# A change to a kernel

A Trainium2 kernel in raw Bass. Each change is traced through the code before it is run; then its result is given, and at the end why.

## The inputs

From the reference program:

~~~python
D_MODEL = 1024
BATCH = 1
SEQ = 256
DEPTH = 2
CHUNK = 64
N_A = DEPTH // 2
N_B = DEPTH - N_A
N_DENSE = (DEPTH + 1) // 2
N_MOE = DEPTH // 2
RET_HEADS = 8
RET_DK = D_MODEL // RET_HEADS
RET_DV = 2 * D_MODEL // RET_HEADS
RET_IN = 2 * RET_HEADS * RET_DK + 2 * RET_HEADS * RET_DV
ROPE_BASE = 10000.0
SB_HEADS = 16
SB_DH = D_MODEL // SB_HEADS
Q_BLOCK = 128
FF_DENSE = 2816
N_EXPERTS = 8
TOP_K = 2
FF_EXPERT = 3584
EPS = 1e-6
kernel_name = "yoco_retention_stickbreaking_moe_adaln"
_drawn_inputs = setup_inputs
def setup_inputs(seed: int = 0) -> dict:
    key = jax.random.key(seed)
    ks = jax.random.split(key, 24)
    D = D_MODEL
    def nrm(k, shape, fan_in, s=1.0):
        return jax.random.normal(k, shape, jnp.float32) * (s * fan_in ** -0.5)
    def gain(k, shape):
        return 1.0 + 0.02 * jax.random.normal(k, shape, jnp.float32)
    x = jax.random.normal(ks[0], (BATCH, SEQ, D), jnp.float32)
    c = jax.random.normal(ks[1], (BATCH, D), jnp.float32)
    offset = jax.random.randint(ks[2], (BATCH, 1), 0, 4096, dtype=jnp.int32)
    positions = offset + jnp.arange(SEQ, dtype=jnp.int32)[None, :]
    return {
        "x": x,
        "c": c,
        "positions": positions,
        "ada_w": nrm(ks[3], (DEPTH, D, 6 * D), D, 0.5),
        "ada_b": 0.02 * jax.random.normal(ks[4], (DEPTH, 6 * D), jnp.float32),
        "norm_mix": gain(ks[5], (DEPTH, D)),
        "norm_ff": gain(ks[6], (DEPTH, D)),
        "ret_w_in": nrm(ks[7], (N_A, D, RET_IN), D),
        "ret_gn": gain(ks[8], (N_A, RET_HEADS * RET_DV)),
        "ret_w_out": nrm(ks[9], (N_A, RET_HEADS * RET_DV, D), RET_HEADS * RET_DV),
        "kv_ada_w": nrm(ks[10], (D, 2 * D), D, 0.5),
        "kv_ada_b": 0.02 * jax.random.normal(ks[11], (2 * D,), jnp.float32),
        "kv_norm": gain(ks[12], (D,)),
        "kv_w": nrm(ks[13], (D, 2 * SB_HEADS * SB_DH), D),
        "sb_w_q": nrm(ks[14], (N_B, D, SB_HEADS * SB_DH), D),
        "sb_w_out": nrm(ks[15], (N_B, SB_HEADS * SB_DH, D), SB_HEADS * SB_DH),
        "ff_w_in": nrm(ks[16], (N_DENSE, D, 2 * FF_DENSE), D),
        "ff_w_out": nrm(ks[17], (N_DENSE, FF_DENSE, D), FF_DENSE),
        "moe_router": nrm(ks[18], (N_MOE, D, N_EXPERTS), D),
        "moe_w_in": nrm(ks[19], (N_MOE, N_EXPERTS, D, 2 * FF_EXPERT), D),
        "moe_w_out": nrm(ks[20], (N_MOE, N_EXPERTS, FF_EXPERT, D), FF_EXPERT),
        "final_norm": gain(ks[21], (D,)),
    }
def setup_inputs(seed=0):
    import zlib
    import numpy as np
    out = dict(_drawn_inputs(seed))
    spreads = {}
    factors = {'norm_mix': 5.543,
     'norm_ff': 4.844,
     'ret_gn': 8.0,
     'kv_ada_b': 6.269,
     'kv_norm': 25.569,
     'final_norm': 7.467}
    for name, (base, spread) in spreads.items():
        noise = np.random.default_rng([zlib.crc32(name.encode()), seed]).standard_normal(out[name].shape)
        drawn = base * np.exp(spread * noise) if base else spread * noise
        out[name] = __import__('jax').numpy.asarray(drawn.astype(out[name].dtype))
    for name, factor in factors.items():
        out[name] = (out[name] * factor).astype(out[name].dtype)
    return out
~~~

## The kernel

This version passes the check below. Parts that the changes do not touch are left out, as marked.

~~~python
from contextlib import ExitStack
import numpy as np
import concourse.bass as bass
from concourse import mybir
P = 128
S = 256
D = 1024
NB = S // P
KC = D // P
TW = 512
RET_HEADS, DK, DV, CHUNK = 8, 128, 256, 64
PAIRS = RET_HEADS // 2
SB_HEADS, DH = 16, 64
# ... lines 14 to 17 left out
ET = FE // TW
EPS = 1e-6
RAW, RING = 6, 3
DMA_SCRATCH = 2048
PAIR_STEPS = 5
HALF = 2048
U_RET = 0
# ... lines 25 to 32 stand in the diff
MIX0, FF0, KVM, MIX1, FF1 = 0, 24, 48, 64, 88
V_MIX, V_FF, V_KVN, V_GN, V_C = 112, 128, 144, 152, 168
def trunk(nc, x_d, c_d, pos_d, ada_w, ada_b, norm_mix, norm_ff, ret_w_in, ret_gn, ret_w_out, kv_ada_w,
          kv_ada_b, kv_norm, kv_w, sb_w_q, sb_w_out, ff_w_in, ff_w_out, router, moe_w_in, moe_w_out,
          final_norm, decay_d, freq_d, out_d):
    f32, f32r, i32, u32 = mybir.dt.float32, mybir.dt.float32r, mybir.dt.int32, mybir.dt.uint32
    ALU, ACT, AX = mybir.AluOpType, mybir.ActivationFunctionType, mybir.AxisListType
    ds = bass.ds
    ctx = ExitStack()
    with ctx:
        def sb(name, shape, dt=f32):
            return ctx.enter_context(nc.sbuf_tensor(name, shape, dt))
        def sem(name):
            return ctx.enter_context(nc.semaphore(name))
        raw = sb("raw", [P, RAW, HALF])
        w_hi = sb("w_hi", [P, RING, HALF], f32r)
        w_lo = sb("w_lo", [P, RING, HALF], f32r)
        x = sb("x", [P, NB, D])
        hT_hi = sb("hT_hi", [P, KC, S], f32r)
        hT_lo = sb("hT_lo", [P, KC, S], f32r)
        ada = sb("ada", [P, 2, HALF])
        acc = sb("acc", [P, 2, TW])
        gate_m = sb("gate_m", [P, D])
        gate_f = sb("gate_f", [P, D])
        RA = sb("RA", [P, 8192], f32r)
        FA = sb("FA", [P, 9216])
        ident = sb("ident", [P, P])
        ones = sb("ones", [P, P])
        before = sb("before", [P, P])
        after = sb("after", [P, P])
        slot_no = sb("slot_no", [P, P])
        causal = sb("causal", [P, P])
        vec = sb("vec", [P, 176])
        modc = sb("modc", [P, 112])
# ... lines 67 to 71 left out
        tsum = sb("tsum", [P, 4])
# ... lines 73 to 76 left out
        ps = ctx.enter_context(nc.psum_tensor("ps", [P, 8, 512], f32))
        def fa(off, *shape):
            n = int(np.prod(shape))
            v = FA[:, off:off + n]
            if len(shape) == 1:
                return v
            names = "abcd"[:len(shape)]
            return v.rearrange(f"p ({' '.join(names)}) -> p {' '.join(names)}", **dict(zip(names, shape)))
# ... lines 85 to 103 left out
        diag0, diag1 = fa(1024, KC, P), fa(0, KC, P)
        xn = fa(6144, NB, D)
        xn0 = fa(2048, NB, D)
        h32 = fa(6144, KC, S)
        h32_0 = fa(2048, KC, S)
        def h32_at(q):
            return h32_0 if q == 0 else h32
        f_sa = fa(0, NB, FW)
        f_g = fa(512, NB, FW)
        f_tmp = fa(1024, NB, D)
        fT_hi = ra(0, 2, S)
        fT_lo = ra(512, 2, S)
# ... lines 116 to 122 stand in the diff
        diag2 = diag3 = ada_flat[:, 3072:4096].rearrange("p (c q) -> p c q", c=KC)
# ... lines 124 to 131 stand in the diff
        y32 = fa(0, D)
        e_sa = fa(2048, TW)
        e_g = fa(2560, TW)
        ht = fa(5120, D)
        hk_hi = hT_hi[:, :, :].rearrange("p c s -> p (c s)").rearrange("p (b d) -> p b d", b=NB)
        hk_lo = hT_lo[:, :, :].rearrange("p c s -> p (c s)").rearrange("p (b d) -> p b d", b=NB)
        hg_hi = ra(0, KC, P)
# ... lines 139 to 143 left out
        y_hi = ra(3584, D)
        y_lo = ra(4608, D)
        logit, gate_e, sel, slot, oh1, oh2, mx = (fa(3072 + 16 * n, NB, NE) for n in range(7))
# ... lines 147 to 152 left out
        small_in = sem("small_in"); pos_in = sem("pos_in"); x_in = sem("x_in"); rw_in = sem("rw_in")
        fnorm_in = sem("fnorm_in"); ang_ok = sem("ang_ok"); rs_ok = sem("rs_ok")
        const_ok = sem("const_ok"); pchain = sem("pchain")
        vecT_done = sem("vecT_done"); vec_ok = sem("vec_ok"); cond_ok = sem("cond_ok")
        w_in = [sem(f"w_in{n}") for n in range(RAW)]
        hi_done = sem("hi_done"); lo_done = sem("lo_done"); w_used = sem("w_used")
        ada_in = [sem("ada_in0"), sem("ada_in1")]
        ada_step = sem("ada_step"); first_done = sem("first_done"); first_ok = sem("first_ok"); first_in = sem("first_in")
        acc_red = sem("acc_red"); mod_ok = sem("mod_ok")
        vchain = sem("vchain"); achain = sem("achain")
        decay_in = sem("decay_in")
        ss_ok = sem("ss_ok"); rt_ok = sem("rt_ok"); xn_ok = sem("xn_ok")
        xT_done = sem("xT_done"); h32a_ok = sem("h32a_ok"); h32b_ok = sem("h32b_ok"); h_hi_ok = sem("h_hi_ok"); h_ok = sem("h_ok")
        scol_ok = sem("scol_ok")
        qk_ev = sem("qk_ev"); v_ev = sem("v_ev"); gs_ok = sem("gs_ok"); roped = sem("roped")
        qkT_done = sem("qkT_done"); qkT_ev = sem("qkT_ev"); sc_done = sem("sc_done"); pt_ok = sem("pt_ok")
        pv_done = sem("pv_done"); var_ok = sem("var_ok"); sd_ok = sem("sd_ok"); r_ok = sem("r_ok")
        outT_done = sem("outT_done"); r32_ok = sem("r32_ok"); rTh_ok = sem("rTh_ok"); rTl_ok = sem("rTl_ok")
        diag_ok = sem("diag_ok"); gbc_done = sem("gbc_done"); gbc_ev = sem("gbc_ev")
# ... lines 172 to 178 stand in the diff
        rt_done = sem("rt_done"); dm_ok = sem("dm_ok"); ex_ok = sem("ex_ok")
        sel_ok = sem("sel_ok"); cnt_done = sem("cnt_done"); npass_ok = sem("npass_ok")
        hk_done = sem("hk_done"); hk_hi_ok = sem("hk_hi_ok"); hk_ok = sem("hk_ok"); yg_ok = sem("yg_ok")
        hot_ok = sem("hot_ok"); ga_done = sem("ga_done"); hgh_ok = sem("hgh_ok"); hgl_ok = sem("hgl_ok")
        hgT_done = sem("hgT_done"); ht_ok = sem("ht_ok"); yacc_ok = sem("yacc_ok")
        hotT_done = sem("hotT_done"); hotT_ok = sem("hotT_ok")
        esa_ok = sem("esa_ok"); eg_ok = sem("eg_ok"); eT_done = sem("eT_done")
        eTh_ok = sem("eTh_ok"); eTl_ok = sem("eTl_ok"); yh_ok = sem("yh_ok")
        yl_ok = sem("yl_ok"); scat_done = sem("scat_done")
        o_ok = sem("o_ok"); stored = sem("stored")
        block = ctx.enter_context(nc.Block())
        def before_half(c, m=0):
            return 2 * c + 2 * RAW * m
        @block.sync
        def _(sp):
            def free(c, m=0):
                if c >= RAW:
                    sp.wait_ge(lo_done, before_half(c - RAW + 1, m))
# ... lines 197 to 203 left out
            def load_half(c, m, w, row, col):
                free(c, m)
                sp.dma_start(slot4(c, 0, TW), cols_of(w, row, col, TW)).then_inc(w_in[c % RAW], 32)
            def load_half2(c, m, w, row, col_a, col_b):
                free(c, m)
                for n, col in enumerate((col_a, col_b)):
                    sp.dma_start(slot4(c, n * FW, FW), cols_of(w, row, col, FW)).then_inc(w_in[c % RAW], 16)
# ... lines 211 to 214 left out
            def load_ada(u, h, k=0):
                t = u if u < 3 else u + 1
                w, t0 = (ada_w[0], 0) if t < 12 else (kv_ada_w, 12) if t < 16 else (ada_w[1], 16)
                if u > 0:
                    sp.wait_ge(ada_step, 8 * (u - 1) + 4 * (h + 1) + 16 * k)
                sp.dma_start(ada[:, h, :].rearrange("p (t n) -> p t n", t=4),
                             cols_of(w, h * 4 * P, k * 2 * TW + (t - t0) * TW, TW)).then_inc(ada_in[h], 16)
            for row, src in ((0, ada_b[0]), (48, kv_ada_b), (64, ada_b[1])):
                n = src.shape[0] // P
                sp.dma_start(rows[row:row + n, 0, :], src.rearrange("(r c) -> r c", c=P)).then_inc(small_in, 16)
# ... lines 225 to 234 left out
            for h in range(2):
                sp.dma_start(ada_first[:, h, :].rearrange("p (t n) -> p t n", t=4),
                             cols_of(ada_w[0], h * 4 * P, 3 * TW, TW)).then_inc(first_in, 16)
# ... lines 238 to 246 left out
            with sp.Fori(0, PAIRS - 1) as k:
# ... lines 248 to 252 left out
                sp.wait_ge(ada_step, 26 + 16 * k)
# ... lines 254 to 286 left out
            load_ada(14, 0)
            load_in(c + 9, 0, 3, 1)
            load_ada(14, 1)
            load_rows(c + 10, 0, ff_w_out[0], 4 * P)
            with sp.Fori(0, 3) as k:
                for o in range(2):
                    load_in(c + 11 + 3 * o, k, 2 * k + (4 + o), 0)
                    load_in(c + 12 + 3 * o, k, 2 * k + (4 + o), 1)
                    load_ada(15 + o, 0, k)
                    load_rows(c + 13 + 3 * o, k, ff_w_out[0], k * 4 * P + (3 + o) * 2 * P)
                    load_ada(15 + o, 1, k)
            load_in(c + 29, 0, 10, 0)
            load_in(c + 30, 0, 10, 1)
            load_ada(21, 0)
# ... lines 301 to 315 stand in the diff
                def load_ab(c, m, e, col):
                    for ab in range(2):
                        load_tile(c + 2 * ab, m, w_ab, e * D, col + ab * FE)
                def load_out(c, m, e, row):
                    for h in range(2):
                        load_rows(c + h, m, w_dn, e * FE + (row + h * 2 * P))
                def later_tiles(e, m):
                    with sp.Fori(0, ET - 1) as k:
                        load_ab(U_MOE + 4, m + k, e, k * TW + TW)
                        load_out(U_MOE + 8, m + k, e, k * TW)
                load_ab(U_MOE, m_pass, 0, 0)
# ... lines 327 to 339 left out
            sp.dma_start(fnorm, final_norm.rearrange("(a d) -> a d", a=1).to_broadcast([P, D])).then_inc(fnorm_in, 16)
# ... lines 341 to 345 left out
        def _(pool):
# ... lines 347 to 359 left out
            def diagonal(g, dg, col, tiles):
                pool.wait_ge(mod_ok, tiles)
# ... lines 362 to 364 left out
            def rope(i):
                cs, sn = (t[:, :, :].unsqueeze(2).to_broadcast([P, NB, 4, DK // 2]) for t in (cos, sin))
                src = qk.rearrange("p b (g r f) -> p b g r f", g=4, r=2)
                dst = qkr.rearrange("p b (g r f) -> p b g r f", g=4, r=2)
# ... lines 369 to 398 left out
        def _(pe):
            def passes(out, a_hi, a_lo, b_hi, b_lo, first, last):
                pe.matmul(out, a_hi, b_hi, start=first, stop=False)
                pe.matmul(out, a_hi, b_lo, start=False, stop=False)
                return pe.matmul(out, a_lo, b_hi, start=False, stop=last)
            def landed(c, m, q):
                pe.wait_ge(lo_done, before_half(c, m) + (q + 1))
            def by_rows(c, m, a_hi, a_lo, kc0, blocks, bank0, first, last_one):
                s = c % RING
                for t in range(2):
                    landed(c, m, t)
                    for b in range(blocks):
                        tok = slice(b * P, (b + 1) * P)
                        for n in range(2):
                            cols = slice(t * D + n * TW, t * D + (n + 1) * TW)
# ... lines 414 to 416 left out
            def reduce_ada(u, bank, k=0):
                pe.wait_ge(ada_step, 8 * (u + 1) + 16 * k)
                for c in range(4):
                    last = pe.transpose(ps[:, bank, c * P:(c + 1) * P], acc[:, u % 2, c * P:(c + 1) * P], ident[:, :])
                last.then_inc(acc_red, 1)
# ... lines 422 to 429 left out
            def broadcast_gate(g, dg, bank):
                pe.wait_ge(diag_ok, g + 1)
                for n in range(2):
                    last = pe.matmul(ps[:, bank + n, :], ones[:, :],
                                     dg[:, 4 * n:4 * n + 4, :].rearrange("p c q -> p (c q)"), start=True, stop=True)
                last.then_inc(gbc_done, 1)
# ... lines 436 to 443 left out
            for c in range(4):
                for kc in range(KC):
                    cols = slice(kc % 4 * TW + c * P, kc % 4 * TW + (c + 1) * P)
# ... lines 447 to 459 left out
            def tile(c, m, banks, q=None, a_hi=hT_hi, a_lo=hT_lo):
                for h in range(2):
                    s = (c + h) % RING
                    for t in range(4):
                        if t % 2 == 0:
                            if q is not None:
                                pe.wait_ge(h_ok, 4 * q + 2 * h + t // 2 + 1)
                            landed(c + h, m, t // 2)
                        kc = 4 * h + t
                        cols = slice(t * TW, (t + 1) * TW)
                        for b, bank in enumerate(banks):
                            tok = slice(b * P, (b + 1) * P)
                            last = passes(ps[:, bank, :], a_hi[:, kc, tok], a_lo[:, kc, tok],
                                          w_hi[:, s, cols], w_lo[:, s, cols], kc == 0, kc == KC - 1)
                        if t % 2:
                            last.then_inc(w_used, 1)
            def mix(i):
                pe.wait_ge(pt_ok, i + 1)
                pe.wait_ge(v_ev, i + 1)
                for hd in range(2):
                    vc = slice(hd * DV, (hd + 1) * DV)
# ... lines 481 to 522 left out
            for m in range(8):
# ... lines 524 to 528 left out
                if m == 1:
                    pe.wait_ge(mod_ok, 2 * PAIRS + 2)
                    mix(PAIRS - 1)
                    reduce_ada(10, 6)
                if m == 3:
                    pe.wait_ge(mod_ok, 11)
# ... lines 535 to 539 left out
                if m == 5:
                    pe.wait_ge(gbc_ev, 1)
# ... lines 542 to 544 left out
            pe.wait_ge(x_ok, 2)
# ... lines 546 to 565 left out
            pe.wait_ge(h_ok, 8)
            ff_T(0)
            def ff_two(i, m):
                for o in range(2):
                    c = U_FF + 2 + 3 * o
                    ff_in(c, m, 2 * i + (1 + o))
                    pe.wait_ge(mod_ok, 2 * i + (13 + o))
                    reduce_ada(13 + o, 3, i)
                    ff_out(c + 2, m, 2 * i + o, isinstance(i, int) and o == 0, False)
                    ff_T(2 * i + (1 + o))
            ff_two(0, 0)
            with pe.Fori(0, 4) as k:
                ff_two(k + 1, k + 1)
            ff_out(U_FF + 32, 0, FT - 1, False, True)
            pe.wait_ge(mod_ok, 23)
# ... lines 581 to 624 stand in the diff
            def tails(c):
# ... lines 626 to 679 stand in the diff
            pe.wait_ge(h32b_ok, 10)
            for b in range(NB):
                for c in range(KC):
                    last = pe.transpose(ps[:, 2 * b + c // 4, (c % 4) * P:(c % 4 + 1) * P],
                                        h32[:, c, b * P:(b + 1) * P], ident[:, :])
            last.then_inc(hk_done, 1)
            pe.wait_ge(rw_in, 16)
            for b in range(NB):
                for kc in range(KC):
                    last = pe.matmul(ps[:, 4, b * NE:(b + 1) * NE], h32[:, kc, b * P:(b + 1) * P], rw[:, kc, :],
                                     start=kc == 0, stop=kc == KC - 1)
# ... lines 691 to 697 left out
            def up(c, m, bank):
                for h in range(2):
                    s = (c + h) % RING
                    for t in range(4):
                        if t % 2 == 0:
                            landed(c + h, m, t // 2)
                        kc, cols = 4 * h + t, slice(t * TW, (t + 1) * TW)
                        last = passes(ps[:, bank, :], hg_hi[:, kc, :], hg_lo[:, kc, :], w_hi[:, s, cols],
                                      w_lo[:, s, cols], kc == 0, kc == KC - 1)
                        if t % 2:
                            last.then_inc(w_used, 1)
# ... lines 709 to 717 left out
            def gather(ne):
                pe.wait_ge(hot_ok, ne + 1)
                for n in range(2):
                    cols = slice(n * TW, (n + 1) * TW)
# ... lines 722 to 736 left out
            def scatter(ne):
                pe.wait_ge(yl_ok, ne + 1)
                pe.wait_ge(hotT_ok, ne + 1)
                for b in range(NB):
                    for n in range(2):
                        o, cols = ps[:, 6 - 2 * b + n, :], slice(n * TW, (n + 1) * TW)
# ... lines 743 to 745 left out
            def step(j, me, ne, more=True):
# ... lines 747 to 790 left out
        def _(act):
            steps = Chain(act, achain)
            def split_quarters(c, m, first, end):
                for n in range(first, end):
                    cn, cols = c + n // 2, slice(n % 2 * HALF // 2, (n % 2 + 1) * HALF // 2)
                    if n == first or n % 2 == 0:
                        act.wait_ge(w_in[cn % RAW], 32 * (cn // RAW + 1) + 32 * m)
                    if cn >= RING:
                        act.wait_ge(w_used, before_half(cn - RING, m) + (n % 2 + 1))
                    act.activation(w_hi[:, cn % RING, cols], raw[:, cn % RAW, cols], ACT.Copy).then_inc(hi_done, 1)
            def split(c, m=0):
                split_quarters(c, m, 0, 2)
# ... lines 803 to 816 left out
            def modulate(q, n, shift, hT_free, dst=hT_hi):
                def bank(i):
# ... lines 819 to 841 left out
            def gate_out(g, tile, bank):
                act.wait_ge(gbc_done, g + 1)
                act.activation(tile[:, :].rearrange("p (n q) -> p n q", n=2), ps[:, bank:bank + 2, :],
                               ACT.Copy).then_inc(gbc_ev, 1)
# ... lines 846 to 865 left out
            def pair_of_heads(i, m):
# ... lines 867 to 880 left out
                act.wait_ge(w_used, before_half(4, m))
                act.activation(v_t, ps[:, 2:4, :], ACT.Copy).then_inc(v_ev, 1)
# ... lines 883 to 893 left out
                act.wait_ge(w_used, before_half(6, m))
# ... lines 895 to 913 left out
            def ff_act(j, c, m):
                act.wait_ge(w_used, before_half(c, m))
# ... lines 916 to 918 left out
            def ff_high(j):
                act.wait_ge(fT_done, j + 1)
                act.activation(fT_hi.rearrange("p c s -> p (c s)"), ps[:, 2, :], ACT.Copy).then_inc(fTh_ok, 1)
# ... lines 922 to 927 left out
                    c, j = U_FF + 2 + 3 * o, 2 * k + (1 + o)
                    split_quarters(c, k, 5, 8)
                    ff_act(j, c + 2, k)
                    split_quarters(c, k, 8, 11)
                    ff_high(j)
            split_quarters(U_KV + 1, 0, 1, 4)
# ... lines 934 to 978 stand in the diff
                act.wait_ge(u_ok, c + 1)
# ... lines 980 to 1006 stand in the diff
            act.activation(hk_hi.rearrange("p b (n q) -> p (b n) q", n=2), ps[:, 0:4, :], ACT.Copy)\
               .then_inc(hk_hi_ok, 1)
            split(U_MOE + 2)
            act.wait_ge(dm_ok, 1)
            act.activation(stat[:, 34:36], stat[:, 32:34], ACT.Exp).then_inc(ex_ok, 1)
            def tile_silu(n, c, m):
                act.wait_ge(w_used, before_half(c, m))
                act.activation(e_sa, ps[:, 0, :], ACT.Silu).then_inc(esa_ok, 1)
            def tile_high(n):
                act.wait_ge(eT_done, n + 1)
                act.activation(eT_hi.rearrange("p c s -> p (c s)"), ps[:, 2, :], ACT.Copy).then_inc(eTh_ok, 1)
            def gathered_out(ne):
                act.wait_ge(ga_done, ne + 1)
                act.activation(ht.rearrange("p (n q) -> p n q", n=2), ps[:, 6:8, :], ACT.Copy).then_inc(ht_ok, 1)
# ... lines 1021 to 1024 left out
            def y_high(ne):
                act.wait_ge(yg_ok, ne + 1)
                act.activation(y_hi, y32, ACT.Copy).then_inc(yh_ok, 1)
            def step(j, me, ne, more=True):
# ... lines 1029 to 1041 left out
                if j == 2:
                    act.wait_ge(hotT_done, ne + 1)
                    act.activation(hotT, ps[:, 3, 0:S], ACT.Copy).then_inc(hotT_ok, 1)
# ... lines 1045 to 1074 left out
        def _(dve):
            steps = Chain(dve, vchain)
            v = nc.vector
            def split_quarters(c, m, first, end):
                for n in range(first, end):
                    cn, cols = c + n // 2, slice(n % 2 * HALF // 2, (n % 2 + 1) * HALF // 2)
                    dve.wait_ge(hi_done, before_half(cn, m) + (n % 2 + 1))
                    v.tensor_tensor(w_lo[:, cn % RING, cols], raw[:, cn % RAW, cols],
                                    w_hi[:, cn % RING, cols].bitcast(f32), ALU.subtract).then_inc(lo_done, 1)
            def split(c, m=0):
                split_quarters(c, m, 0, 2)
            def ada_steps(u, first, end, k=0):
                a, k8 = acc[:, u % 2, :], 16 * k
                for kc in range(first, end):
                    h, cols = kc // 4, slice(kc % 4 * TW, (kc % 4 + 1) * TW)
# ... lines 1090 to 1099 left out
            def woven(c, m, quarters, u, chunks, k=0):
                (q0, q1), (s0, s1) = quarters, chunks
                done = s0
                for q in range(q0, q1):
                    split_quarters(c, m, q, q + 1)
                    upto = s0 + (s1 - s0) * (q - q0 + 1) // (q1 - q0)
                    ada_steps(u, done, upto, k)
                    done = upto
            def mod_out(u, bank, k=0):
                t = u if u < 3 else u + 1
                dve.wait_ge(acc_red, u + 1 + 2 * k)
                if u > 0:
                    dve.wait_ge(mod_ok, u + 2 * k)
                steps.link(v.tensor_reduce(tsum[:, :], ps[:, bank, :].rearrange("p (c q) -> p c q", c=4), AX.X, ALU.add))
                col = slice(4 * t, 4 * t + 4) if isinstance(k, int) and k == 0 else ds(8 * k + 4 * t, 4)
                v.tensor_tensor(modc[:, col], tsum[:, :], vec[:, col], ALU.add).then_inc(mod_ok, 1)
# ... lines 1116 to 1125 left out
            def modulate(q, n, shift, dst=hT_lo, hi=hT_hi):
                def bank(i):
# ... lines 1128 to 1148 left out
            def add_gated(bank, gate, tmp):
                for b in range(NB):
                    y = ps[:, bank + 2 * b:bank + 2 * b + 2, :]
                    t = tmp[:, b, :].rearrange("p (n q) -> p n q", n=2)
                    steps.link(v.tensor_tensor(t, y, gate[:, :].rearrange("p (n q) -> p n q", n=2), ALU.mult))
                    v.tensor_tensor(x[:, b, :], x[:, b, :], tmp[:, b, :], ALU.add).then_inc(x_ok, 1)
# ... lines 1155 to 1190 left out
            def low_r(i):
                dve.wait_ge(outT_done, i + 1)
                for c in range(4):
                    col = V_GN + 4 * i + c
# ... lines 1195 to 1205 left out
            def group_norm(i):
# ... lines 1207 to 1219 left out
                for n in range(4):
                    b, hd = n // 2, n % 2
                    cols = slice(hd * DV, (hd + 1) * DV)
# ... lines 1223 to 1227 left out
                for n in range(4):
                    b, hd = n // 2, n % 2
                    cols = slice(hd * DV, (hd + 1) * DV)
# ... lines 1231 to 1267 left out
            dve.wait_ge(w_used, before_half(U_FF))
            dve.wait_ge(gbc_ev, 2)
# ... lines 1270 to 1301 left out
            split_quarters(U_KV + 1, 0, 1, 2)
            scale_col(2, KVM + SC, V_KVN, 15)
            scale_col(3, MIX1 + SC, V_MIX + KC, 19)
            split_quarters(U_KV + 1, 0, 2, 3)
            dve.wait_ge(w_used, before_half(U_KV))
            add_gated(4, gate_f, f_tmp)
            split_quarters(U_KV + 1, 0, 3, 4)
            mod_out(23, 3)
# ... lines 1310 to 1325 stand in the diff
                dve.wait_ge(z_used, c + 1)
# ... lines 1327 to 1357 stand in the diff
            v.tensor_tensor(hk_lo.rearrange("p b (n q) -> p (b n) q", n=2), ps[:, 0:4, :],
                            hk_hi.rearrange("p b (n q) -> p (b n) q", n=2).bitcast(f32), ALU.subtract).then_inc(hk_ok, 1)
            dve.wait_ge(rt_done, 1)
            steps.link(v.tensor_copy(logit, ps[:, 4, 0:2 * NE].rearrange("p (b e) -> p b e", b=NB)))
            for b in range(NB):
                ins = v.max(mx[:, b, :], logit[:, b, :])
            steps.link(ins)
# ... lines 1365 to 1367 left out
            steps.link(ins)
            steps.link(v.tensor_copy(stat[:, 36:40].rearrange("p (b k) -> p b k", b=NB), ridx[:, :, 0:2]))
# ... lines 1370 to 1374 left out
            v.tensor_tensor(sel, oh1, oh2, ALU.add).then_inc(sel_ok, 1)
# ... lines 1376 to 1395 left out
            v.tensor_scalar(npass_t[:, :], stat[:, 16:17], float(P), 1.0, ALU.is_gt, ALU.add).then_inc(npass_ok, 1)
            split(U_MOE + 2)
            def tile_product(n, c, m):
                dve.wait_ge(esa_ok, n + 1)
                dve.wait_ge(w_used, before_half(c, m))
# ... lines 1401 to 1410 left out
            def y_gated(ne, c, m):
                dve.wait_ge(w_used, before_half(c, m))
                v.tensor_tensor(y32.rearrange("p (n q) -> p n q", n=2), ps[:, 4:6, :],
                                gate_f[:, :].rearrange("p (n q) -> p n q", n=2), ALU.mult).then_inc(yg_ok, 1)
# ... lines 1415 to 1423 left out
            def step(j, me, ne, e, more=True):
# ... lines 1425 to 1485 left out
class Chain:
    def __init__(self, engine, semaphore):
        self.engine, self.semaphore, self.n, self.base, self.kept = engine, semaphore, 0, 0, []
    def link(self, instruction):
        self.n += 1
        instruction.then_inc(self.semaphore, 1)
        self.engine.wait_ge(self.semaphore, self.base + self.n)
# ... lines 1493 to 1506 left out
    both = np.concatenate([table[:, :P, :], table[:, P:, P:]], axis=2)
# ... lines 1508 to 1525 left out
~~~

## The check

Each version is built for the chip and then run in the instruction-level simulator with its race detector on. The run must end, and the outputs must be finite and agree with the reference within bounds. A version can fail by a data race, a semaphore race, a deadlock, NaN or inf, wrong values, a read of memory that it has not written, or a refusal by the build. The simulator fills memory that was never written with NaN and refuses most reads of bytes that still belong to an earlier tile.

## Change 1, to the kernel above

~~~diff
--- before.py
+++ after.py
@@ -25,8 +25,9 @@
 U_OUT = U_RET + 6 * PAIRS
 U_FF = U_OUT + 8
 U_KV = U_FF + 3 * FT
-U_Q = U_KV + 8
-U_SBO = U_Q + 4
+U_Q = U_KV + 4
+U_V = U_Q + 4
+U_SBO = U_V + 4
 U_MOE = U_SBO + 4
 MOE_U = 6 * ET
 SH, SC, G = 0, 8, 16
@@ -116,7 +117,6 @@
         v_all = fa(0, NB, D)
         qT = fa(2048, KC, S)
         kT = fa(4096, KC, S)
-        qk_t = (fa(8192, NB, 512), fa(6144, NB, 512))
         hq_hi = ra(0, KC, S)
         hq_lo = ra(2048, KC, S)
         ada_flat = ada[:, :, :].rearrange("p a b -> p (a b)")
@@ -124,8 +124,8 @@
         oT_hi = ra(0, KC, S)
         oT_lo = ra(2048, KC, S)
         def at_buf(c, n):
-            src = (FA[:, 6144:9216] if c % 2 == 0 else ada_flat[:, 0:3072])
-            off = (c // 2 % 2) * 1536 + n * 768
+            src = (FA[:, 6144:9216] if c % 4 < 2 else ada_flat[:, 0:3072])
+            off = c % 2 * 1536 + n * 768
             return src[:, off:off + 768].rearrange("p (h t) -> p h t", h=2)
         def on_diagonal(buf):
             return buf.rearrange("p h (t q) -> p h t q", q=P)[:, :, 0:3:2, :]
@@ -172,7 +172,7 @@
         x_ok = sem("x_ok")
         fsa_ok = sem("fsa_ok"); fg_ok = sem("fg_ok"); fT_done = sem("fT_done")
         fTh_ok = sem("fTh_ok"); fTl_ok = sem("fTl_ok")
-        kv_ev = sem("kv_ev"); kqT_done = sem("kqT_done"); kqT_ev = sem("kqT_ev")
+        kv_ev = sem("kv_ev"); kq_ev = sem("kq_ev")
         z_done = sem("z_done"); sm_ok = sem("sm_ok"); lm_ok = sem("lm_ok"); e_ok = sem("e_ok"); z_used = sem("z_used")
         tail_done = sem("tail_done"); u_ok = sem("u_ok"); a0_ok = sem("a0_ok"); am_ok = sem("am_ok")
         av_done = sem("av_done"); oh_ok = sem("oh_ok"); ol_ok = sem("ol_ok")
@@ -301,15 +301,15 @@
             load_rows(c + 31, 0, ff_w_out[0], 9 * 2 * P)
             load_ada(21, 1)
             load_rows(c + 32, 0, ff_w_out[0], 10 * 2 * P)
-            halves = [(kv_w, h, col) for col in (D, D + TW, 0, TW) for h in range(2)]
-            halves += [(w, h, t * TW) for w in (sb_w_q[0], sb_w_out[0]) for t in range(2) for h in range(2)]
-            ada_after = {0: (22, 0), 1: (22, 1), 3: (23, 0), 4: (23, 1), 6: (24, 0), 8: (24, 1), 11: (25, 0), 13: (25, 1),
-                         15: (26, 0)}
+            halves = [(w, h, t * TW) for w in (kv_w, sb_w_q[0]) for t in range(2) for h in range(2)]
+            halves += [(kv_w, h, D + t * TW) for t in range(2) for h in range(2)]
+            halves += [(sb_w_out[0], h, t * TW) for h in range(2) for t in range(2)]
+            ada_after = {0: (22, 0), 1: (22, 1), 3: (23, 0), 4: (23, 1), 6: (24, 0), 7: (24, 1), 8: (25, 0), 9: (25, 1),
+                         10: (26, 0), 11: (26, 1)}
             for n, (w, h, col) in enumerate(halves):
                 load_half(U_KV + n, 0, w, h * 4 * P, col)
                 if n in ada_after:
                     load_ada(*ada_after[n])
-            load_ada(26, 1)
             w_ab = moe_w_in[0].rearrange("e k n -> (e k) n")
             w_dn = moe_w_out[0].rearrange("e k n -> (e k) n")
             def experts(m_pass):
@@ -581,44 +581,51 @@
             reduce_ada(23, 3)
             pe.wait_ge(mod_ok, 24)
             transpose_x(2)
-            def transpose_kq(n):
-                pe.wait_ge(kv_ev, n + 3)
-                bank = 2 * (n % 2)
+            def columns(c, first, end, bank0, q, a_hi, a_lo):
+                for n in range(first, end):
+                    cn, s = c + n // 2, (c + n // 2) % RING
+                    pe.wait_ge(h_ok, 4 * q + n + 1)
+                    landed(cn, 0, n % 2)
+                    for t in (2 * (n % 2), 2 * (n % 2) + 1):
+                        kc = 4 * (n // 2) + t
+                        for k in range(4):
+                            wc = slice(t * TW + k * P, t * TW + (k + 1) * P)
+                            o = ps[:, bank0 + k // 2, (k % 2) * S:(k % 2 + 1) * S]
+                            pe.matmul(o, w_hi[:, s, wc], a_hi[:, kc, :], start=kc == 0 and k % 2 == 0, stop=False,
+                                      skip_group_check=True)
+                            pe.matmul(o, w_hi[:, s, wc], a_lo[:, kc, :], start=False, stop=False,
+                                      skip_group_check=True)
+                            last = pe.matmul(o, w_lo[:, s, wc], a_hi[:, kc, :], start=False, stop=kc == KC - 1,
+                                             skip_group_check=True)
+                    last.then_inc(w_used, 1)
+            def token_rows(c, n, bank0, step, a_hi, a_lo, kc0, first, last_one):
+                landed(c, 0, n)
+                for t in (2 * n, 2 * n + 1):
+                    cols = slice(t * TW, (t + 1) * TW)
+                    for b in range(NB):
+                        tok = slice(b * P, (b + 1) * P)
+                        last = passes(ps[:, bank0 + step * b, :], a_hi[:, kc0 + t, tok], a_lo[:, kc0 + t, tok],
+                                      w_hi[:, c % RING, cols], w_lo[:, c % RING, cols], first and t == 0,
+                                      last_one and t == 3)
+                last.then_inc(w_used, 1)
+            def values(t, n):
+                token_rows(U_V + 2 * t + n // 2, n % 2, 4 + 2 * t, 1, hT_hi, hT_lo, 4 * (n // 2), n < 2, n >= 2)
+            def out_rows(h, t, n):
+                token_rows(U_SBO + 2 * h + t, n, 4 + t, 2, oT_hi, oT_lo, 4 * h, h == 0, h == 1)
+            def reduce_last(u):
+                pe.wait_ge(ada_step, 8 * (u + 1))
+                if u > 24:
+                    pe.wait_ge(mod_ok, u)
                 for c in range(4):
-                    for b in range(NB):
-                        last = pe.transpose(ps[:, bank + c // 2, (c % 2) * S + b * P:(c % 2) * S + (b + 1) * P],
-                                            qk_t[n % 2][:, b, c * P:(c + 1) * P], ident[:, :])
-                last.then_inc(kqT_done, 1)
-            pe.wait_ge(x_ok, 4)
-            tile(U_KV, 0, (4, 5), 2)
-            tile(U_KV + 2, 0, (6, 7))
-            pe.wait_ge(kv_ev, 1)
-            tile(U_KV + 4, 0, (4, 5))
-            pe.wait_ge(kv_ev, 2)
-            tile(U_KV + 6, 0, (6, 7))
-            pe.wait_ge(h_ok, 16)
-            reduce_ada(24, 2)
-            transpose_kq(0)
-            tile(U_Q, 0, (4, 5), 3, hq_hi, hq_lo)
-            pe.wait_ge(mod_ok, 25)
-            transpose_kq(1)
-            tile(U_Q + 2, 0, (6, 7), 3, hq_hi, hq_lo)
-            pe.wait_ge(kqT_ev, 1)
-            transpose_kq(2)
-            pe.wait_ge(kqT_ev, 2)
-            transpose_kq(3)
-            reduce_ada(25, 4)
-            reduce_ada(26, 5)
+                    last = pe.transpose(ps[:, c, 384:512], acc[:, u % 2, c * P:(c + 1) * P], ident[:, :])
+                last.then_inc(acc_red, 1)
             def scores(c):
-                if c < 2:
-                    pe.wait_ge(kqT_ev, c + 3)
-                elif c == 2:
-                    pe.wait_ge(mod_ok, 27)
-                else:
-                    pe.wait_ge(u_ok, c - 2)
+                pe.wait_ge(kq_ev, 3 + c // 4)
+                if c >= 2:
+                    pe.wait_ge(u_ok, c - 1)
                 for h in range(2):
                     r = slice(DH * h, DH * (h + 1))
-                    o = ps[:, 2 * (c % 3) + h, :]
+                    o = ps[:, 2 * (c % 2) + h, :]
                     pe.matmul(o[:, 0:S], kT[r, c, 0:P], qT[r, c, :], start=True, stop=True)
                     last = pe.matmul(o[:, S:384], kT[r, c, P:S], qT[r, c, P:S], start=True, stop=True)
                 last.then_inc(z_done, 1)
@@ -626,54 +633,85 @@
                 pe.wait_ge(lm_ok, c + 1)
                 lm = at_buf(c, 1)
                 for h in range(2):
-                    o = ps[:, 2 * (c % 3) + h, :]
+                    o = ps[:, 2 * (c % 2) + h, :]
                     pe.matmul(o[:, 0:S], after[:, :], lm[:, h, 0:S], start=True, stop=False)
                     pe.matmul(o[:, P:S], ones[:, :], lm[:, h, S:384], start=False, stop=True)
                     last = pe.matmul(o[:, S:384], after[:, :], lm[:, h, S:384], start=True, stop=True)
                 last.then_inc(tail_done, 1)
             def mix_values(c):
+                pe.wait_ge(kv_ev, 1 + c // 4)
                 pe.wait_ge(am_ok, c + 1)
-                if c >= 2:
+                if c < 2:
+                    pe.wait_ge(mod_ok, 27)
+                else:
                     pe.wait_ge(ol_ok, c - 1)
                 a = at_buf(c, 0)
                 for h in range(2):
-                    o = ps[DH * h:DH * (h + 1), 6 + c % 2, :]
+                    r, s = slice(DH * h, DH * (h + 1)), 2 * (c % 2)
                     vc = slice((2 * c + h) * DH, (2 * c + h + 1) * DH)
-                    pe.matmul(o[:, 0:S], v_all[:, 0, vc], a[:, h, 0:S], start=True, stop=False)
-                    last = pe.matmul(o[:, P:S], v_all[:, 1, vc], a[:, h, S:384], start=False, stop=True)
+                    pe.matmul(ps[r, s, 384:512], v_all[:, 0, vc], a[:, h, 0:P], start=True, stop=True)
+                    pe.matmul(ps[r, s + 1, 384:512], v_all[:, 0, vc], a[:, h, P:S], start=True, stop=False)
+                    last = pe.matmul(ps[r, s + 1, 384:512], v_all[:, 1, vc], a[:, h, S:384], start=False, stop=True)
                 last.then_inc(av_done, 1)
+            pe.wait_ge(x_ok, 4)
+            columns(U_KV, 0, 4, 4, 2, hT_hi, hT_lo)
+            columns(U_KV + 2, 0, 4, 6, 2, hT_hi, hT_lo)
+            pe.wait_ge(kq_ev, 1)
+            columns(U_Q, 0, 4, 4, 3, hq_hi, hq_lo)
+            reduce_last(24)
+            pe.wait_ge(kq_ev, 2)
+            columns(U_Q + 2, 0, 2, 6, 3, hq_hi, hq_lo)
             scores(0)
+            columns(U_Q + 2, 2, 4, 6, 3, hq_hi, hq_lo)
+            reduce_last(25)
             scores(1)
-            for g in range(KC // 2):
-                c = 2 * g
-                if c + 2 < KC:
-                    scores(c + 2)
-                if g:
-                    mix_values(c - 2)
-                    mix_values(c - 1)
-                tails(c)
-                tails(c + 1)
-                if c + 3 < KC:
-                    scores(c + 3)
-            mix_values(KC - 2)
-            mix_values(KC - 1)
-            broadcast_gate(2, diag2, 4)
+            values(0, 0)
+            tails(0)
+            values(0, 1)
+            reduce_last(26)
+            scores(2)
+            tails(1)
+            values(0, 2)
+            scores(3)
+            values(0, 3)
+            tails(2)
+            pe.wait_ge(kq_ev, 4)
+            values(1, 0)
+            mix_values(0)
+            mix_values(1)
+            scores(4)
+            tails(3)
+            values(1, 1)
+            mix_values(2)
+            scores(5)
+            tails(4)
+            values(1, 2)
+            mix_values(3)
+            scores(6)
+            tails(5)
+            values(1, 3)
+            pe.wait_ge(kv_ev, 2)
+            pe.wait_ge(ol_ok, 4)
+            out_rows(0, 0, 0)
+            mix_values(4)
+            scores(7)
+            tails(6)
+            out_rows(0, 0, 1)
+            mix_values(5)
+            tails(7)
+            out_rows(0, 1, 0)
+            mix_values(6)
+            out_rows(0, 1, 1)
+            mix_values(7)
+            pe.wait_ge(ol_ok, KC - 1)
             pe.wait_ge(u_ok, KC)
+            broadcast_gate(2, diag2, 0)
             pe.wait_ge(ol_ok, KC)
             for t in range(2):
-                for h in range(2):
-                    c = U_SBO + 2 * t + h
-                    for q in range(4):
-                        if q % 2 == 0:
-                            landed(c, 0, q // 2)
-                        kc, cols = 4 * h + q, slice(q * TW, (q + 1) * TW)
-                        for b in range(NB):
-                            tok = slice(b * P, (b + 1) * P)
-                            last = passes(ps[:, 2 * b + t, :], oT_hi[:, kc, tok], oT_lo[:, kc, tok],
-                                          w_hi[:, c % RING, cols], w_lo[:, c % RING, cols], kc == 0, kc == KC - 1)
-                        if q % 2:
-                            last.then_inc(w_used, 1)
-            broadcast_gate(3, diag3, 6)
+                out_rows(1, t, 0)
+                out_rows(1, t, 1)
+            broadcast_gate(3, diag3, 2)
+            pe.wait_ge(gbc_ev, 4)
             pe.wait_ge(x_ok, 6)
             transpose_x(3)
             pe.wait_ge(h32a_ok, 10)
@@ -934,45 +972,25 @@
             root_mean_square(2)
             modulate(2, 2, KVM + SH, U_KV - 2)
             modulate(3, 2, MIX1 + SH, 0, hq_hi)
-            def tile_out(n, dst):
+            def kq_out(n):
                 act.wait_ge(w_used, before_half(U_KV + 2 * n + 2))
-                bank = 4 + 2 * (n % 2)
-                act.activation(dst, ps[:, bank:bank + 2, :], ACT.Copy).then_inc(kv_ev, 1)
-            def kq_out(n):
-                act.wait_ge(kqT_done, n + 1)
-                bank = 2 * (n % 2)
-                dst = (kT if n < 2 else qT)[:, 4 * (n % 2):4 * (n % 2) + 4, :]
+                bank, half = 4 + 2 * (n % 2), 4 * (n % 2)
+                dst = (kT if n < 2 else qT)[:, half:half + 4, :]
                 act.activation(dst.rearrange("p (n c) s -> p n (c s)", n=2), ps[:, bank:bank + 2, :], ACT.Copy,
-                               scale=1.0 if n < 2 else DH ** -0.5).then_inc(kqT_ev, 1)
-            split_quarters(U_KV, 0, 6, 9)
-            tile_out(0, v_all[:, :, 0:TW])
-            split_quarters(U_KV, 0, 9, 13)
-            tile_out(1, v_all[:, :, TW:D])
-            split_quarters(U_KV, 0, 13, 17)
-            tile_out(2, qk_t[0])
-            split_quarters(U_KV, 0, 17, 21)
-            act.wait_ge(h_ok, 16)
-            tile_out(3, qk_t[1])
-            kq_out(0)
-            split_quarters(U_KV, 0, 21, 25)
-            tile_out(4, qk_t[0])
-            kq_out(1)
-            split_quarters(U_KV, 0, 25, 29)
-            act.wait_ge(kqT_done, 2)
-            tile_out(5, qk_t[1])
-            kq_out(2)
-            kq_out(3)
-            split_quarters(U_KV, 0, 29, 30)
+                               scale=1.0 if n < 2 else DH ** -0.5).then_inc(kq_ev, 1)
+            def values_out(t):
+                act.wait_ge(w_used, before_half(U_V + 2 * t + 2))
+                act.activation(v_all[:, :, t * TW:(t + 1) * TW], ps[:, 4 + 2 * t:6 + 2 * t, :], ACT.Copy)\
+                   .then_inc(kv_ev, 1)
             def decline(c):
                 act.wait_ge(z_done, c + 1)
-                if c == 1:
+                if c == 2:
                     act.wait_ge(ada_step, 27 * 8)
                 if c >= 4:
                     act.wait_ge(av_done, c - 3)
                 b0 = at_buf(c, 0)
-                steps.link(act.activation(b0, ps[:, 2 * (c % 3):2 * (c % 3) + 2, 0:384], ACT.Abs))
+                steps.link(act.activation(b0, ps[:, 2 * (c % 2):2 * (c % 2) + 2, 0:384], ACT.Abs))
                 act.activation(b0, b0, ACT.Exp, scale=-1.0).then_inc(e_ok, 1)
-            def logarithm(c):
                 act.wait_ge(e_ok, c + 1)
                 act.activation(at_buf(c, 0), at_buf(c, 0), ACT.Ln, bias=ones[:, 0:1]).then_inc(sm_ok, 1)
             def weights(c):
@@ -980,27 +998,68 @@
                 act.activation(at_buf(c, 0), at_buf(c, 0), ACT.Exp).then_inc(a0_ok, 1)
             def high_o(c):
                 act.wait_ge(av_done, c + 1)
-                act.activation(oT_hi[:, c, :], ps[:, 6 + c % 2, 0:S], ACT.Copy).then_inc(oh_ok, 1)
-            for c in range(0, KC, 2):
-                for h in range(2):
-                    decline(c + h)
-                    if c:
-                        weights(c - 2 + h)
-                logarithm(c)
-                logarithm(c + 1)
-                if c:
-                    high_o(c - 2)
-                    high_o(c - 1)
+                s = 2 * (c % 2)
+                act.activation(oT_hi[:, c, :].rearrange("p (b q) -> p b q", b=NB), ps[:, s:s + 2, 384:512],
+                               ACT.Copy).then_inc(oh_ok, 1)
+            def quarter(n):
+                split_quarters(U_KV, 0, n, n + 1)
+            for n in range(6, 10):
+                quarter(n)
+            kq_out(0)
+            for n in range(10, 14):
+                quarter(n)
+            kq_out(1)
+            act.preload_act_table_set("natural_log_exp_and_others")
+            for n in range(14, 18):
+                quarter(n)
+            kq_out(2)
+            quarter(18)
+            quarter(19)
+            decline(0)
+            quarter(20)
+            quarter(21)
+            kq_out(3)
+            decline(1)
+            quarter(22)
+            weights(0)
+            quarter(23)
+            decline(2)
+            weights(1)
+            quarter(24)
+            decline(3)
+            quarter(25)
+            values_out(0)
+            weights(2)
+            quarter(26)
+            high_o(0)
+            high_o(1)
+            decline(4)
+            weights(3)
+            quarter(27)
+            high_o(2)
+            decline(5)
+            weights(4)
+            quarter(28)
+            high_o(3)
+            decline(6)
+            weights(5)
+            quarter(29)
+            values_out(1)
+            quarter(30)
+            high_o(4)
+            decline(7)
+            weights(6)
+            quarter(31)
             act.dma_start(rw, router[0].rearrange("(t p) e -> p t e", p=P)).then_inc(rw_in, 16)
-            weights(KC - 2)
-            weights(KC - 1)
-            high_o(KC - 2)
-            high_o(KC - 1)
-            gate_out(2, gate_m, 4)
-            split_quarters(U_KV, 0, 30, 32)
-            gate_out(3, gate_f, 6)
+            high_o(5)
+            weights(7)
+            split_quarters(U_MOE, 0, 0, 1)
+            high_o(6)
+            split_quarters(U_MOE, 0, 1, 2)
+            high_o(7)
+            gate_out(2, gate_m, 0)
+            gate_out(3, gate_f, 2)
             root_mean_square(3)
-            split(U_MOE)
             modulate(4, 3, FF1 + SH, 0, None)
             split(U_MOE + 1)
             act.wait_ge(hk_done, 1)
@@ -1310,16 +1369,20 @@
             normed(2)
             modulate(2, 2, KVM + SH)
             modulate(3, 2, MIX1 + SH, hq_lo, hq_hi)
-            woven(U_KV, 0, (6, 14), 24, (0, 8))
-            woven(U_KV, 0, (14, 22), 25, (0, 8))
-            mod_out(24, 2)
-            woven(U_KV, 0, (22, 30), 26, (0, 8))
-            mod_out(25, 4)
-            mod_out(26, 5)
+            def mod_last(u):
+                dve.wait_ge(acc_red, u + 1)
+                dve.wait_ge(mod_ok, u)
+                steps.link(v.tensor_reduce(tsum[:, :], ps[:, 0:4, 384:512], AX.X, ALU.add))
+                v.tensor_tensor(modc[:, 4 * u + 4:4 * u + 8], tsum[:, :], vec[:, 4 * u + 4:4 * u + 8],
+                                ALU.add).then_inc(mod_ok, 1)
+            woven(U_KV, 0, (6, 10), 24, (0, 8))
+            woven(U_KV, 0, (10, 14), 25, (0, 8))
+            mod_last(24)
+            woven(U_KV, 0, (14, 18), 26, (0, 8))
             mask = causal[:, :].unsqueeze(1).unsqueeze(1).to_broadcast([P, 2, 2, P])
             def softplus(c):
                 dve.wait_ge(sm_ok, c + 1)
-                z = ps[:, 2 * (c % 3):2 * (c % 3) + 2, 0:384]
+                z = ps[:, 2 * (c % 2):2 * (c % 2) + 2, 0:384]
                 b0, b1 = at_buf(c, 0), at_buf(c, 1)
                 steps.link(v.scalar_tensor_tensor(b1, z, 0.0, b0, ALU.max, ALU.add))
                 v.tensor_tensor(b0, z, b1, ALU.subtract).then_inc(z_used, 1)
@@ -1327,31 +1390,63 @@
                 v.tensor_tensor(on_diagonal(b1), on_diagonal(b1), mask, ALU.mult).then_inc(lm_ok, 1)
             def log_weights(c):
                 dve.wait_ge(tail_done, c + 1)
-                v.tensor_tensor(at_buf(c, 0), at_buf(c, 0), ps[:, 2 * (c % 3):2 * (c % 3) + 2, 0:384],
+                v.tensor_tensor(at_buf(c, 0), at_buf(c, 0), ps[:, 2 * (c % 2):2 * (c % 2) + 2, 0:384],
                                 ALU.subtract).then_inc(u_ok, 1)
             def low_o(c):
                 dve.wait_ge(oh_ok, c + 1)
-                v.tensor_tensor(oT_lo[:, c, :], ps[:, 6 + c % 2, 0:S], oT_hi[:, c, :].bitcast(f32),
+                s = 2 * (c % 2)
+                v.tensor_tensor(oT_lo[:, c, :].rearrange("p (b q) -> p b q", b=NB), ps[:, s:s + 2, 384:512],
+                                oT_hi[:, c, :].rearrange("p (b q) -> p b q", b=NB).bitcast(f32),
                                 ALU.subtract).then_inc(ol_ok, 1)
-            for g in range(KC // 2):
-                c = 2 * g
-                softplus(c)
-                softplus(c + 1)
-                log_weights(c)
-                log_weights(c + 1)
-                if c:
-                    low_o(c - 2)
-                    low_o(c - 1)
-            low_o(KC - 2)
-            low_o(KC - 1)
-            split_quarters(U_KV, 0, 30, 32)
+            def quarter(n):
+                split_quarters(U_KV, 0, n, n + 1)
+            quarter(18)
+            mod_last(25)
+            quarter(19)
+            softplus(0)
+            quarter(20)
+            quarter(21)
+            mod_last(26)
+            softplus(1)
+            quarter(22)
+            log_weights(0)
+            quarter(23)
+            log_weights(1)
+            softplus(2)
+            quarter(24)
+            softplus(3)
+            quarter(25)
+            log_weights(2)
+            quarter(26)
+            low_o(0)
+            low_o(1)
+            log_weights(3)
+            softplus(4)
+            quarter(27)
+            low_o(2)
+            log_weights(4)
+            softplus(5)
+            quarter(28)
+            low_o(3)
+            log_weights(5)
+            softplus(6)
+            quarter(29)
+            quarter(30)
+            low_o(4)
+            log_weights(6)
+            softplus(7)
+            quarter(31)
+            low_o(5)
+            log_weights(7)
+            split_quarters(U_MOE, 0, 0, 1)
+            low_o(6)
+            split_quarters(U_MOE, 0, 1, 2)
+            low_o(7)
             scale_col(4, FF1 + SC, V_FF + KC, 25)
             dve.wait_ge(w_used, before_half(U_MOE))
             dve.wait_ge(gbc_ev, 3)
-            add_gated(0, gate_m, f_tmp)
-            split_quarters(U_MOE, 0, 0, 1)
+            add_gated(4, gate_m, f_tmp)
             normed(3)
-            split_quarters(U_MOE, 0, 1, 2)
             modulate(4, 3, FF1 + SH, None)
             split(U_MOE + 1)
             dve.wait_ge(hk_hi_ok, 1)
~~~

### Trace

1. Inventory, in diff order.
- Unit numbers: U_Q = U_KV+4, new U_V = U_KV+8, U_SBO = U_KV+12. U_MOE stays at U_KV+16.
- `qk_t` is gone. `at_buf` picks FA 6144:9216 for c%4<2, else ada 0:3072, at offset c%2*1536+n*768.
- Semaphores: `kq_ev` replaces `kqT_done` and `kqT_ev`.
- SP: halves reordered to K, Q, V, then out by (h, t). Ada loads 22..26 follow n = 0..11.
- PE: `columns` writes K and Q transposed into banks 4..7. `token_rows`, `values` and `out_rows` also use banks 4..7. `reduce_last` writes columns 384:512 of banks 0..3. Scores and tails use banks 2*(c%2)+h, columns 0:384. `mix_values` uses columns 384:512 of those banks. Gates use banks 0 to 3.
- ACT: `kq_out`, `values_out`, a table preload, merged `decline`, new `high_o` and new order.
- DVE: `mod_last`, new order, `add_gated(4, ...)`.

2. Is weight use in ring order? PE consumes quarters 0..7 (K), 8..15 (Q), 16..23 (V), 24..31 (out). `out_rows(h,t,n)` reads U_SBO+2h+t, and `for h in range(2) for t in range(2)` loads in that order. ACT quarter n waits for `w_used` past quarter n-6. The counts agree.

3. Do two halves in one bank destroy each other in `columns`? At kc=0, k=0 has `start=True` and clears the whole bank's bits. k=1 has start=False on clear bits, so its first pass overwrites and the later passes add. k=2 and k=3 do the same in the next bank. The Trainium skill's PSUM page allows exactly this idiom: first flag only once, disjoint columns. `kq_out` maps bank n, half c onto chunks half..half+3, which is the order `scores` reads. Operands are f32r weights [128,128] against [128,256], with fp32 output in PSUM.

4. `values(t,n)`: n=0 starts at t=0, n=1 and n=2 do not start, n=3 stops. `out_rows` starts only for h=0, first row, in banks 4+t+2b. `add_gated(4)` reads banks 4+2b..5+2b, the same layout. Bank reuse: values(0) follows kq_ev 3, values(1) waits for kq_ev 4, and out_rows(0) waits for `kv_ev` 2 and `ol_ok` 4. These overwrites are guarded.

5. Scratch bytes. decline(0) overwrites h32 at FA 6144; scores(0) comes after `columns(U_Q, ...)`, which waits for h_ok 16. Chunk 1 ends at 6144+3072 = 9216, inside FA. decline(2) writes ada only after `act.wait_ge(ada_step, 27 * 8)`. decline(4) reuses buffer 0 after av_done 1, and decline(7) buffer 3 after av_done 4. `f_tmp` overlaps v_all and qT, but w_used 32 comes after mix_values(7). The pool lines for am_ok and the diagonals are left out.

6. Ada loads. load_ada(26,0) waits for step 204 after half 10, whose slot needs unit 4. load_ada(26,1) waits for 208 after half 11, whose slot needs unit 5. DVE reaches quarters 8..13 before u=26, and quarter 14 is half 7, already requested. mod_last(24) waits for acc_red 25, which PE reaches with quarters 8..11 landed. No cycle.

7. Deadlock trace of attention, start. scores(0) needs kq_ev 3, given after ACT quarter 17, which needs use of quarter 11. softplus(0) follows decline(0), tails(0) needs lm_ok 1, scores(2) needs u_ok 1. DVE reaches log_weights(0) after mod_last(26), which needs reduce_last(26); that stands before scores(2). Middle: ACT quarter 26 needs use of quarter 20, `values(1, 0)`, ahead of mix_values(0). low_o(0) and low_o(1) need high_o(0) and high_o(1), both before decline(4). tails(3) then releases log_weights(3). End: scores(7) needs u_ok 6, tails(7) needs lm_ok 8, weights(7) needs u_ok 8, MoE quarters need use of 26 and 27, mix_values(7) needs ol_ok 6. Every wait has an earlier reachable producer.

8. Output bytes of the mix. mix_values(0) writes bank 0 partitions 0:64 and 64:128, columns 384:512, then the same in bank 1. Its first-flag clear touches bits, not the tail data in 0:384. mix_values(2) waits for ol_ok 1, so low_o(0) has read. reduce_last(26) data is covered by mod_ok 27. ACT and DVE read them as [128,2,128], matching the two query blocks. Values are right if accesses do not collide.

9. Banks rather than bytes: can another engine be in bank 0 during these writes? `reduce_last(24)` fills banks 0..3 and raises acc_red to 25. DVE's mod_last(24) then reads `ps[:, 0:4, 384:512]`. PE proceeds to `columns(U_Q + 2, 0, 2, ...)`, whose quarters 12 and 13 DVE split before mod_last(24), and to scores(0) writing bank 0. scores(0) waits for kq_ev 3 only; c=0 has no u_ok wait. ACT gives kq_ev 3 after hi quarters 14..17 and w_used for quarter 11. Its printed waits never include mod_ok 25. PE write and DVE read of bank 0, all quadrants, are therefore unordered.

10. Is that one isolated? reduce_last(25) comes after scores(0) and writes bank 0 columns 384:512 while ACT's `decline(0)` may read bank 0 columns 0:384 from z_done 1. reduce_last(25) waits for ada_step 208 and mod_ok 25, neither tied to decline(0) having read.

11. Middle trip. tails(2) raises tail_done 3, and DVE log_weights(2) reads banks 0 and 1. PE continues with values(1,0), whose quarter 20 is long landed, and mix_values(0), which writes banks 0 and 1. Its waits are kv_ev 1, am_ok 1 and mod_ok 27; u_ok 3 is absent. kv_ev 1 needs w_used 20 and ACT quarter 25, not log_weights(2). This pair too has no order between engines.

12. The replaced code kept the mix in banks 6 and 7, and `scores` in three separate pairs. The PSUM page states that TensorE writing and VectorE or ScalarE accessing one bank and quadrant together collide even on disjoint columns, and that semaphores must guard by bank and quadrant. The new layout guards by columns only.

13. Weighing. Ring order, accumulation flags, scratch reuse and wait cycles all close. `preload_act_table_set` is a builder call whose definition is not printed; it changes no data. What stays open is the bank sharing of steps 9 to 11, met first around reduce_last(24)/scores(0). Byte ranges are disjoint, so a detector that compares only bytes would let it through. The forecast is an unordered PSUM bank conflict, with real doubt over how finely the detector looks.

Verdict before the run: it fails with a data race (chance of passing: 45 in 100).

### Result

The version failed with a data race.

~~~text
PsumBankConflict: PSUM bank conflict (core 0): PE WRITE(ps) and the earlier DVE READ(ps) both use PSUM bank 0, partitions 0-31, and nothing orders them: the earlier instruction is DVE instruction #585 and engine PE is only synchronized with DVE instructions through #582.
Prior Instruction I-7560 : DVE TensorReduce wait:S[mod_ok]>=24 out=[dt.float32@tsum_set:[[4, 128], [1, 4]]] in=[dt.float32@ps_set+384:[[4096, 128], [512, 4], [1, 128]]] op=AluOpType.add axis=AxisListType.X  update:S[vchain]++1
Current Instruction I-2721 :  PE Matmult wait:S[kq_ev]>=3 out=[dt.float32@ps_set:[[4096, 128], [1, 256]]] in=[dt.float32@FA_set+2048:[[9216, 64], [1, 256]], dt.float32@FA_set+4096:[[9216, 64], [1, 128]]] start_tensor_calc=True stop_tensor_calc=True tile_size=(64, 128) tile_position=(0, 0) 
~~~

## Trying a fix

Steps 9 to 11 found it: DVE #585 is the `tensor_reduce` of `mod_last(24)`, still unordered against the PE matmul of `scores(0)`, which waited only for `kq_ev` 3. The repair must also cover `decline`, `softplus`, `log_weights`, `high_o` and `low_o` in banks 0 to 3 against every later PE write.

~~~diff
--- before.py
+++ after.py
@@ -617,4 +617,5 @@
                 if u > 24:
                     pe.wait_ge(mod_ok, u)
+                    pe.wait_ge(e_ok, u - 24)
                 for c in range(4):
                     last = pe.transpose(ps[:, c, 384:512], acc[:, u % 2, c * P:(c + 1) * P], ident[:, :])
@@ -622,6 +623,10 @@
             def scores(c):
                 pe.wait_ge(kq_ev, 3 + c // 4)
-                if c >= 2:
+                if c < 2:
+                    pe.wait_ge(mod_ok, 25 + c)
+                else:
                     pe.wait_ge(u_ok, c - 1)
+                if c >= 4:
+                    pe.wait_ge(ol_ok, c - 3)
                 for h in range(2):
                     r = slice(DH * h, DH * (h + 1))
@@ -632,4 +637,6 @@
             def tails(c):
                 pe.wait_ge(lm_ok, c + 1)
+                if c >= 3:
+                    pe.wait_ge(ol_ok, c - 1)
                 lm = at_buf(c, 1)
                 for h in range(2):
@@ -642,4 +649,8 @@
                 pe.wait_ge(kv_ev, 1 + c // 4)
                 pe.wait_ge(am_ok, c + 1)
+                if c == 0:
+                    pe.wait_ge(u_ok, 3)
+                elif c < 6:
+                    pe.wait_ge(lm_ok, c + 3)
                 if c < 2:
                     pe.wait_ge(mod_ok, 27)
~~~

Each PE write into banks 0 to 3 now follows the last ACT or DVE access there: `mod_ok` and `e_ok` cover the reductions, `lm_ok` and `u_ok` the mixes, `ol_ok` the scores and tails. The new risk is a wait cycle. Traced through the printed orders, each producer is reachable; for example `low_o(5)` precedes `log_weights(7)`, so `tails(7)` can wait for `ol_ok` 6. The left-out pool lines and a fault hidden behind the first remain in doubt. Chance of passing: 85 in 100.

The patched version passed the check.

In the patched version the check found no race, deadlock or wrong value; that version was not run on a chip. The waits cure the fault and keep the column layout. They give up overlap: `scores(1)` now stands behind `mod_last(25)`, and `mix_values(0)` behind `log_weights(2)`. In `scores`, the `ol_ok` waits for c = 5 to 7 repeat what `tails(3)` to `tails(5)` already waited for. No hunk was tested alone. The order before `mix_values(7)` rests on left-out Pool lines behind `am_ok`.

## Why change 1 failed

The deciding rule is the Trainium skill's PSUM page: two engines in one bank and quadrant need a semaphore, whatever the columns. The check applies it by bank and partitions.

Before the change, reduction 24 used bank 2 alone, and `transpose_kq(1)` followed a wait for `mod_ok` 25. The mix had banks 6 and 7 to itself. A chip would be harmed when the accesses overlap: the page measures error 1004 and wrong reads.

The trace in hindsight. Step 9 decided it: it named the pair that the check reported and the missing `mod_ok` 25.

The result settles the doubt of step 13: the detector compares banks and partitions, since columns 384:512 and 0:256 do not overlap. The pairs of steps 10 and 11 were never reported, because the check stopped at the first. The patched version orders both: `reduce_last(25)` waits for `e_ok` 1, and `mix_values(0)` for `u_ok` 3. Its pass does not show that each would have failed alone.

Step 5 left the Pool lines behind `am_ok` open, and they are still not printed.

To carry over. When a change makes engines share PSUM banks, list each PE write and each DVE or ACT access by bank and 32-partition quadrant, and find the semaphores that order every pair from two different engines in one bank and quadrant, ACT against DVE included, even where the columns are disjoint.
